# A change to a kernel

A Trainium2 kernel in Tile for eight cores. Each change is traced through the code before it is run; then its result is given, and at the end why.

## The inputs

From the reference program:

~~~python
D_MODEL = 1024
BATCH = 1
SEQ = 512
DEPTH = 1
ATTN_HEADS = 8
HEAD_DIM = 64
ATTN_WIDTH = ATTN_HEADS * HEAD_DIM
IDX_HEADS = 8
IDX_DIM = 64
TOPK_MAX = 256
Q_BLOCK = 128
POOL_WINDOWS = (2, 4, 8, 16)
POOL_GROUPS = len(POOL_WINDOWS)
POOL_WIDTH = D_MODEL - ATTN_WIDTH
POOL_GROUP_DIM = POOL_WIDTH // POOL_GROUPS
REL_BUCKETS = 32
REL_MAX_DIST = 128
N_GROUPS = 4
EXPERTS_PER_GROUP = 8
N_EXPERTS = N_GROUPS * EXPERTS_PER_GROUP
TOP_K_INNER = 2
D_EXPERT = 256
LN_EPS = 1e-5
DEEPNORM_ALPHA = (2 * DEPTH) ** 0.25
DEEPNORM_BETA = (8 * DEPTH) ** -0.25
Q_OFF = 0
K_OFF = Q_OFF + ATTN_WIDTH
V_OFF = K_OFF + ATTN_WIDTH
IQ_OFF = V_OFF + ATTN_WIDTH
IK_OFF = IQ_OFF + IDX_HEADS * IDX_DIM
IW_OFF = IK_OFF + IDX_DIM
P_OFF = IW_OFF + IDX_HEADS
IN_WIDTH = P_OFF + POOL_WIDTH
kernel_name = 'hybrid_dsa_pool_hmoe_deepnorm'
_drawn_inputs = setup_float32
def setup_float32(seed: int = 0) -> dict:
    key = jax.random.key(0)
    ks = jax.random.split(key, 17)
    nrm = lambda k, shape, s: jax.random.normal(k, shape, jnp.float32) * s
    col_scale = jnp.ones((IN_WIDTH,), jnp.float32).at[V_OFF:IQ_OFF].set(DEEPNORM_BETA)
    return {
        'x': nrm(ks[0], (BATCH, SEQ, D_MODEL), 1.0),
        'w_in': nrm(ks[1], (DEPTH, D_MODEL, IN_WIDTH), D_MODEL ** -0.5) * col_scale,
        'w_pool': nrm(ks[2], (DEPTH, POOL_GROUPS, POOL_GROUP_DIM, POOL_GROUP_DIM), POOL_GROUP_DIM ** -0.5),
        'pool_scale': 1.0 + nrm(ks[3], (DEPTH, POOL_WIDTH), 0.05),
        'w_out': nrm(ks[4], (DEPTH, D_MODEL, D_MODEL), D_MODEL ** -0.5) * DEEPNORM_BETA,
        'rel_bias': nrm(ks[5], (REL_BUCKETS, ATTN_HEADS), 0.5),
        'ln1_g': 1.0 + nrm(ks[6], (DEPTH, D_MODEL), 0.05),
        'ln1_b': nrm(ks[7], (DEPTH, D_MODEL), 0.02),
        'w_r1': nrm(ks[8], (DEPTH, D_MODEL, N_GROUPS), D_MODEL ** -0.5),
        'b_r1': nrm(ks[9], (DEPTH, N_GROUPS), 0.01),
        'w_r2': nrm(ks[10], (DEPTH, D_MODEL, N_EXPERTS), D_MODEL ** -0.5),
        'b_r2': nrm(ks[11], (DEPTH, N_EXPERTS), 0.01),
        'w_gate': nrm(ks[12], (DEPTH, N_EXPERTS, D_MODEL, D_EXPERT), D_MODEL ** -0.5),
        'w_up': nrm(ks[13], (DEPTH, N_EXPERTS, D_MODEL, D_EXPERT), D_MODEL ** -0.5),
        'w_down': nrm(ks[14], (DEPTH, N_EXPERTS, D_EXPERT, D_MODEL), D_EXPERT ** -0.5) * DEEPNORM_BETA,
        'ln2_g': 1.0 + nrm(ks[15], (DEPTH, D_MODEL), 0.05),
        'ln2_b': nrm(ks[16], (DEPTH, D_MODEL), 0.02),
    }
def setup_float32(seed=0):
    import zlib
    import numpy as np
    out = dict(_drawn_inputs(seed))
    spreads = {}
    factors = {'pool_scale': 3.225, 'rel_bias': 2.778, 'b_r1': 29.891, 'b_r2': 8.0, 'ln2_b': 2.861}
    for name, (base, spread) in spreads.items():
        noise = np.random.default_rng([zlib.crc32(name.encode()), seed]).standard_normal(out[name].shape)
        drawn = base * np.exp(spread * noise) if base else spread * noise
        out[name] = __import__('jax').numpy.asarray(drawn.astype(out[name].dtype))
    for name, factor in factors.items():
        out[name] = (out[name] * factor).astype(out[name].dtype)
    return out
def setup_inputs():
    return {k: jnp.asarray(v).astype(jnp.bfloat16) for k, v in setup_float32(0).items()}
~~~

## The kernel

This version passes the check below. Parts that the changes do not touch are left out, as marked.

~~~python
import math
from statistics import NormalDist
import ml_dtypes
import numpy as np
import concourse.bass as bass
from concourse import mybir
from concourse.libnrt import PhysicalAddress, get_dma_mask_from_physical, logical_to_physical_core_id
F = mybir.ActivationFunctionType
A = mybir.AluOpType
X = mybir.AxisListType.X
BF = mybir.dt.bfloat16
F32 = mybir.dt.float32
U32 = mybir.dt.uint32
I32 = mybir.dt.int32
ENG = mybir.EngineType
NEG = -1.0e30
LOW = -(2.0 ** 127)
ALPHA = 2.0 ** 0.25
EPS = 1e-5
GROUP = [list(range(8))]
CAP = 64
NIT = 4
def input_shard_spec():
    c = ("core_a", "core_b", "hbm")
    return {
        "x": (None, c, None),
        "w_gate": (None, c, None, None),
        "w_up": (None, c, None, None),
        "w_down": (None, c, None, None),
    }
def _rel_bucket(n):
    n = np.maximum(n, 0)
    nf = np.maximum(n, 1).astype(np.float32)
    large = 16 + (np.log(nf / np.float32(16)) / np.float32(math.log(8.0)) * np.float32(16)).astype(np.int32)
    large = np.minimum(large, 31)
    return np.where(n < 16, n, large)
def _consts():
    bf = ml_dtypes.bfloat16
    ident = np.eye(128, dtype=np.float32)
# ... lines 40 to 47 left out
    quad = np.tile(np.eye(32, dtype=np.float32), (4, 4)) / 1024.0
# ... lines 49 to 89 left out
def kernel(tc, ins, outs):
    nc = tc.nc
    PE, V, S, G = nc.tensor, nc.vector, nc.scalar, nc.gpsimd
# ... lines 93 to 98 left out
    tab_d = nc.dram_tensor("tab_scratch", [8, 1024], BF)
# ... lines 100 to 104 left out
        engines={ENG.PE, ENG.Activation, ENG.DVE, ENG.SP}
    ):
        def sb(name, shape, dt=BF, tag=None):
            return sp.tile(shape, dt, name=name, tag=tag or name)
        def ps(shape, dt=F32, tag="b"):
            return pp.tile(shape, dt, name="bank", tag=tag, bufs={"b": 3, "L": 4, "w": 1}[tag])
# ... lines 111 to 113 left out
        def warm(n, w=256):
            for _ in range(n * 512 // w):
                PE.matmul(p_warm[:, 0:w], lhsT=wz[:, 0:128], rhs=wz[:, 0:w], start=True, stop=True)
        def fill(n):
            for _ in range(n):
                PE.matmul(p_warm[:, 0:128], lhsT=wz[:, 0:128], rhs=wz[:, 0:128], start=True, stop=True)
# ... lines 120 to 122 left out
        ident = idd[:, 0:128]
# ... lines 124 to 148 left out
        wgu = sb("wgu", [128, 4, 2, 8, 256])
        wd = sb("wd", [128, 4, 2, 1024])
        loads = []
        def load(o, i, depth=3):
            d = nc.sync.dma_start(out=o, in_=i, allow_slow_non_contiguous=True)
            if len(loads) >= depth:
                tc.add_manual_dep(
                    d.ins, loads[-depth].ins.name,
                    mybir.DependencyInfo(mybir.DependencyClass.Sync, mybir.DependencyReason.DATA),
                    reason="bounded queue depth",
                )
            loads.append(d)
            return d
        def gated(d, gate):
            tc.add_manual_dep(
                d.ins, gate.ins.name,
                mybir.DependencyInfo(mybir.DependencyClass.Sync, mybir.DependencyReason.DATA),
                reason="exchange first",
            )
        V.memset(rbx[:], NEG)
        nc.sync.dma_start(out=xin[:], in_=xs_in[:, :])
        S.dma_start(out=idd[:], in_=id_d[:, :])
# ... lines 171 to 175 left out
        S.dma_start(out=row[:], in_=row_d[bass.ds(S.partition_id(), 1), :, :].rearrange("o p f -> (o p) f"))
# ... lines 177 to 217 left out
        S.dma_start(out=ohc[:], in_=oh_d[:, :])
        S.dma_start(out=rbx[0:32, :], in_=ins["rel_bias"][:, :])
# ... lines 220 to 234 left out
        ) as cc:
# ... lines 236 to 251 left out
            def iq_mm(h, p_iq, k0, k1):
                for k in range(k0, k1):
                    for j in (2 * h, 2 * h + 1):
                        PE.matmul(p_iq[:, j - 2 * h, :], lhsT=w_iq[:, k, j * 128:(j + 1) * 128], rhs=xd[:, k, 0, :], start=(k == 0 and j == 2 * h), stop=(k == 7), skip_group_check=True)
            def iq_copy(h, p_iq):
                jj = slice(2 * h, 2 * h + 2)
                V.tensor_copy(iqblk[0:64, jj, 0:64], p_iq[0:64])
                return V.tensor_copy(iqblk[64:128, jj, 64:128], p_iq[64:128])
            p_iq = [ps([128, 2, 64], tag="L") for _ in range(2)]
# ... lines 261 to 272 left out
            fill(4)
            cc.wait_inc(s_ik, i1, acquire=[ikA[:]])
            relu = sb("relu", [128, 4, 512])
            def dots(j):
                p_d = ps([128, 512], tag="L")
                PE.matmul(p_d[:], lhsT=iqblk[:, j, :], rhs=ikA[:], start=True, stop=True)
                return p_d
# ... lines 280 to 305 left out
            G.tensor_tensor(sig[:], mv[:, 1:2], halfc[:], op=A.pow)
            V.scalar_tensor_tensor(t[:], mv[:, 0:1], row[:, 0:1], row[:, 2:3], op0=A.mult, op1=A.add)
            cc.wait_inc(s_x, i2, acquire=[xA[:]])
            tok4 = (pidP % 2) * 256
            win0 = (pidP // 4 + (pidP + 2) // 8) * 128
            PE.matmul(p_s[:], lhsT=ident, rhs=caus[:], start=False, stop=True, skip_group_check=True)
            xb = sb("xb", [128, 512])
            S.activation(xb[:], p_s[:], F.Copy)
            p_k = ps([128, 256], tag="L")
            for k in range(8):
                PE.matmul(p_k[:], lhsT=wk[:, k, :], rhs=xA[:, k, bass.ds(tok4, 256)], start=(k == 0), stop=(k == 7))
            S.activation(ks[:], p_k[:], F.Copy)
            i3 = cc.remote_dma_broadcast_einops(kA[:], ks[:], remote_sem=s_k, repeat="R p f -> S p R f")
            off = 448 - pid * 64 + (pid // 4 + (pid + 2) // 8) * 128
            def toep(head0, nh, step):
                base = tab_d[head0:head0 + 1, bass.ds(off, 256)]
                return bass.AP(tensor=base.tensor, offset=base.offset, ap=[[1, 64], [step * 1024, nh], [1, 256]])
            wo_k = [4, 5, 6, 7, 0, 1, 2, 3]
            def wo_load(n, depth=3):
                for _ in range(n):
                    k = wo_k.pop(0)
                    load(w_o[:, k, :], wout[:, k, :], depth)
# ... lines 328 to 335 left out
            p_q = ps([64, 512], tag="L")
            for k in range(8):
                PE.matmul(p_q[:], lhsT=wq[:, k, :], rhs=xA[:, k, :], start=(k == 0), stop=(k == 7))
            S.activation(qs[:], p_q[:], F.Copy, scale=0.125)
            i3q = cc.remote_dma_broadcast_einops(qA[:], qs[:], remote_sem=s_q, rearrange="R p (S f) -> S p R f")
            p_vu = ps([128, 4, 128])
            for tt in range(4):
                for k in range(8):
                    PE.matmul(p_vu[:, tt, :], lhsT=xA[:, k, tt * 128:(tt + 1) * 128], rhs=wvu[:, k, :, :].rearrange("p a f -> p (a f)"), start=(k == 0), stop=(k == 7))
            vs_done = S.activation(vs[:], p_vu[:, :, 0:64], F.Copy)
            S.activation(us[:], p_vu[:, :, 64:128], F.Copy)
            warm(3)
            i4 = cc.remote_dma_broadcast_einops(vA[:], vs[:].rearrange("p t f -> p (t f)"), remote_sem=s_v, repeat="R p f -> S p R f")
            def gated_wo(n, gate):
                n0 = len(loads)
                wo_load(n)
                gated(loads[n0], gate)
            junk = sb("junk", [128, 512])
            cnt = sb("cnt", [128, NIT + 1], F32)
            tm = sb("tm", [128, 1], F32)
            V.scalar_tensor_tensor(t[:], sig[:], row[:, 1:2], t[:], op0=A.mult, op1=A.add)
            V.tensor_scalar(dn[:], row[:, 4:4 + NIT], sig[:], None, op0=A.mult)
            for n in range(NIT):
                c = cnt[:, n:n + 1]
                V.tensor_scalar(junk[:], xb[:], t[:], 0.0, op0=A.is_ge, op1=A.add, accum_out=c)
                V.scalar_tensor_tensor(tm[:], dn[:, n:n + 1], -121.0, t[:], op0=A.mult, op1=A.add)
                V.scalar_tensor_tensor(t[:], c, dn[:, n:n + 1], tm[:], op0=A.mult, op1=A.add)
            ind = sb("ind", [128, 512], F32)
            m = sb("m", [128, 1], F32)
# ... lines 365 to 370 left out
            bad = sb("bad", [128, 2], F32)
            V.tensor_scalar(ind[:], p_s[:], t[:], 0.0, op0=A.is_ge, op1=A.add, accum_out=c)
            V.scalar_tensor_tensor(y[:], ind[:], LOW, p_s[:], op0=A.mult, op1=A.add)
            V.tensor_tensor(m[:], row[:, 3:4], c, op=A.subtract)
            V.max(v8[:, 0:8], y[:])
            V.tensor_scalar(pen[:], row[:, 10:26], m[:], LOW, op0=A.is_ge, op1=A.mult)
            V.tensor_scalar(bad[:, 0:1], m[:], 16.5, None, op0=A.is_gt)
            V.scalar_tensor_tensor(v8b[:, 0:8], v8[:, 0:8], LOW / 2, pen[:, 0:8], op0=A.max, op1=A.add)
            V.scalar_tensor_tensor(bad[:, 1:2], m[:], -0.5, bad[:, 0:1], op0=A.is_lt, op1=A.add)
            p_fl = ps([1, 1])
            PE.matmul(p_fl[:], lhsT=bad[:, 1:2], rhs=onec[:], start=True, stop=True)
            fl = sb("fl", [1, 1], I32)
            S.activation(fl[:], p_fl[:], F.Copy)
            p_pl = ps([64, 4, 128])
            for o in range(4):
                PE.matmul(p_pl[:, o, :], lhsT=us[:, o, :], rhs=band[:, 0 if o == 0 else 1, :], start=True, stop=(o == 0))
                if o:
                    PE.matmul(p_pl[:, o, :], lhsT=us[:, o - 1, :], rhs=band[:, 2, :], start=False, stop=True)
            cc.wait_inc(s_q, i3q, acquire=[qA[:]])
            for a in range(2):
                pr = slice(a * 64, a * 64 + 64)
                S.activation(qblk[pr, :, a * 64:a * 64 + 64], qA[:].rearrange("p (j a) f -> p a j f", a=2)[:, a], F.Copy)
            V.match_replace(ind[:], v8b[:, 0:8], y[:], LOW)
            V.max(v8[:, 8:16], ind[:])
            V.scalar_tensor_tensor(v8b[:, 8:16], v8[:, 8:16], LOW / 2, pen[:, 8:16], op0=A.max, op1=A.add)
            V.match_replace(y[:], v8b[:, 8:16], ind[:], LOW)
            fv = nc.values_load(fl[0:1, 0:1], engines=(ENG.DVE,), min_val=0, max_val=128)
            V.tensor_scalar(mb[:], y[:], -1.0e38, NEG, op0=A.is_gt, op1=A.mult)
            p_sc = ps([128, 4])
            for g in range(4):
                PE.matmul(p_sc[:, g:g + 1], lhsT=psrow[0:1, g * 128:(g + 1) * 128], rhs=ones[0:1, 0:1], start=True, stop=True)
            pls_done = S.activation(pls[:], p_pl[:].rearrange("p a b -> p (a b)"), F.Copy)
            i5 = cc.remote_dma_broadcast_einops(plA[:], pls[:], remote_sem=s_pl, rearrange="R p (S f) -> S p R f")
            G.iota(cf[:, 0:64], [[1, CAP]], base=-4096, channel_multiplier=0, allow_small_or_imprecise_dtypes=True)
            G.iota(cf[:, 64:72], [[CAP, 8]], base=CAP, channel_multiplier=0, allow_small_or_imprecise_dtypes=True)
            S.activation(pscale[:], p_sc[:], F.Copy)
            oA = sb("oA", [128, 2, 8, 256])
            gated(G.memset(oA[:], 0.0), pls_done)
            def small(o, i):
                nc.sync.dma_start(out=o, in_=i, allow_slow_non_contiguous=True)
            def spread(j, n):
                base = ins[n][0:1, :]
                small(gq[:, j, :], bass.AP(tensor=base.tensor, offset=base.offset, ap=[[256, 4], [0, 32], [1, 256]]))
# ... lines 414 to 422 left out
            for e in range(4):
                for m, n in ((0, "w_gate"), (1, "w_up")):
                    src = ins[n][0][e].rearrange("(k p) n -> p k n", p=128)
                    for h in range(2):
                        moe_loads.append((wgu[:, e, m, 4 * h:4 * h + 4], src[:, 4 * h:4 * h + 4]))
            for h in range(2):
                for e in range(4):
                    src = ins["w_down"][0][e].rearrange("(k p) n -> p k n", p=128)
                    moe_loads.append((wd[:, e, :, h * 512:(h + 1) * 512], src[:, :, h * 512:(h + 1) * 512]))
            def moe_load(n, gate=None):
                for _ in range(n):
                    d = load(*moe_loads.pop(0), depth=4)
                    if gate is not None:
                        gated(d, gate)
            moe_load(1)
# ... lines 438 to 443 left out
            p_l = [ps([128, 512], tag="L") for _ in range(4)]
            warm(4)
            cc.wait_inc(s_k, i3, acquire=[kA[:]])
            for j in range(4):
                PE.matmul(p_l[j][:], lhsT=qblk[:, j, :], rhs=kA[:, 2 * j:2 * j + 2, :].rearrange("p t f -> p (t f)"), start=True, stop=False, skip_group_check=True)
                PE.matmul(p_l[j][:, bass.ds(win0, 256)], lhsT=jrev, rhs=bias[:, j, :], start=False, stop=True, skip_group_check=True)
            cc.wait_inc(s_v, i4, acquire=[vA[:]])
            cc.wait_inc(s_pl, i5, acquire=[plA[:]])
        catT = sb("catT", [128, 8, 64])
        with tc.If(fv > 0):
            m8 = sb("m8", [128, 8], F32)
            V.tensor_copy(y[:], p_s[:])
# ... lines 456 to 459 left out
            V.tensor_scalar(y[:], y[:], -1.0e38, NEG, op0=A.is_gt, op1=A.mult)
            V.tensor_tensor(mb[:], y[:], ind[:], op=A.add)
        lg = sb("lg", [128, 4, 512], F32)
        P = sb("P", [128, 4, 512])
# ... lines 464 to 467 left out
        PT = sb("PT", [128, 4, 4, 128])
        def soft1(j):
            V.tensor_tensor_reduce(lg[:, j, :], p_l[j][:], mb[:], -1.0, 3.0e38, A.add, A.min, nmax[:, j:j + 1])
            S.activation(P[:, j, :], lg[:, j, :], F.Exp, scale=-1.0, bias=nmax[:, j:j + 1], accum_out=den[:, j:j + 1])
        def soft2(*js):
            for j in js:
                V.reciprocal(rden[:, j:j + 1], den[:, j:j + 1])
            for j in js:
                V.tensor_scalar(dg[:, j, :], ident, rden[:, j:j + 1], None, op0=A.mult)
        def trans(j):
            p_t = ps([128, 4, 128], tag="L")
            for tt in range(4):
                PE.matmul(p_t[:, tt, :], lhsT=P[:, j, tt * 128:(tt + 1) * 128], rhs=dg[:, j, :], start=True, stop=True)
            return p_t
        def evac(j, p_t, dve):
            if dve:
                V.tensor_copy(PT[:, j], p_t[:])
            else:
                S.activation(PT[:, j], p_t[:], F.Copy)
        def pv(j, tag="b"):
            p_av = ps([128, 64], tag=tag)
            for a in range(2):
                h = 2 * j + a
                for tt in range(4):
                    PE.matmul(p_av[a * 64:a * 64 + 64, :], lhsT=vA[:, h, tt * 64:(tt + 1) * 64], rhs=PT[:, j, tt, a * 64:a * 64 + 64], start=(tt == 0), stop=(tt == 3), skip_group_check=True)
            return p_av
        def cat(j, p_av, dve):
            if dve:
                V.tensor_copy(catT[:, j, :], p_av[:])
            else:
                S.activation(catT[:, j, :], p_av[:], F.Copy)
        def oproj(j):
            for hf in range(2):
                PE.matmul(p_o[hf * 64:hf * 64 + 64, :], lhsT=catT[:, j, :], rhs=w_o[:, j, hf * 512:(hf + 1) * 512], start=False, stop=(j == 3), skip_group_check=True)
        for j in range(3):
            soft1(j)
# ... lines 504 to 508 left out
        V.tensor_tensor(catT[:, 4:8, :], p_m[:], pscale[:].unsqueeze(2).to_broadcast([128, 4, 64]), op=A.mult)
        V.tensor_scalar(dg[:, 0, :], ident, rden[:, 0:1], None, op0=A.mult)
        soft1(3)
        p_o = ps([128, 512])
        def pool_o(k, first=False):
            for hf in range(2):
                PE.matmul(p_o[hf * 64:hf * 64 + 64, :], lhsT=catT[:, k, :], rhs=w_o[:, k, hf * 512:(hf + 1) * 512], start=first, stop=False, skip_group_check=True)
        fill(14)
        pool_o(4, True)
# ... lines 518 to 523 left out
        t2 = trans(2)
        evac(0, t0, False)
        soft2(3)
        evac(1, t1, True)
        t3 = trans(3)
        evac(2, t2, False)
        evac(3, t3, True)
        a0 = pv(0)
        cat(0, a0, False)
        a1 = pv(1)
        cat(1, a1, False)
        a2 = pv(2, "L")
        cat(2, a2, False)
        S.preload_act_table(F.Sqrt)
        oproj(0)
# ... lines 539 to 541 left out
        p_gb = [ps([128, 512], tag="L") for _ in range(2)]
        def spread_gb(j):
            for hf in range(2):
                PE.matmul(p_gb[j][hf * 64:hf * 64 + 64, :], lhsT=ones[0:1, 0:64], rhs=gb[0:1, j, hf * 512:(hf + 1) * 512], start=True, stop=True, skip_group_check=True)
        oproj(2)
        oproj(3)
        p_v1 = ps([128, 1])
        PE.matmul(p_v1[:], lhsT=onesf[:], rhs=epsr[:, 1:2], start=True, stop=False)
        spread_gb(0)
        G.tensor_copy(wr[:, :, :, 0:4], wr1[:])
        G.tensor_copy(wr[:, :, :, 8:40], wr2[:])
        def ln_a(res, parts, w, mat, nm, wn=0):
            yy = sb("yy" + nm, [128, w], F32)
            sq = sb("sq" + nm, [128, w])
            n = len(parts)
            st = sb("st" + nm, [128, 2 * n], F32)
            p_st = ps([128, 2])
            warm(wn)
            PE.matmul(p_st[:], lhsT=onesf[:], rhs=epsr[:], start=True, stop=False)
            for h, p_y in enumerate(parts):
                hs = slice(h * w // n, (h + 1) * w // n)
                V.scalar_tensor_tensor(yy[:, hs], res[:, hs], ALPHA, p_y, op0=A.mult, op1=A.add, accum_out=st[:, 2 * h:2 * h + 1])
                S.activation(sq[:, hs], yy[:, hs], F.Square, accum_out=st[:, 2 * h + 1:2 * h + 2])
                PE.matmul(p_st[:], lhsT=mat, rhs=st[:, 2 * h:2 * h + 2], start=False, stop=(h == n - 1))
            return yy, p_st
        def ln_b(yy, p_st, w, g, nm):
            nv = sb("nv" + nm, [128, 1], F32)
            sd = sb("sd" + nm, [128, 1], F32)
            u1 = sb("u1" + nm, [128, w], F32)
            V.tensor_scalar(nv[:], p_st[:, 0:1], p_st[:, 0:1], p_st[:, 1:2], op0=A.mult, op1=A.subtract)
            S.activation(sd[:], nv[:], F.Sqrt, scale=-1.0)
            V.scalar_tensor_tensor(u1[:], yy[:], p_st[:, 0:1], g, op0=A.subtract, op1=A.mult)
            return sd, u1
        def ln_c(sd, u1, b, o):
            V.reciprocal(sd[:], sd[:])
            return V.scalar_tensor_tensor(o, u1[:], sd[:], b, op0=A.mult, op1=A.add)
        hb = sb("hb", [128, 512])
        yy = sb("yy1", [128, 512], F32)
# ... lines 580 to 584 left out
        p_mu = ps([128, 1])
        hv = [slice(0, 256), slice(256, 512)]
        for h in range(2):
            V.scalar_tensor_tensor(yy[:, hv[h]], xr[:, hv[h]], ALPHA, p_o[:, hv[h]], op0=A.mult, op1=A.add, accum_out=st[:, h:h + 1])
            PE.matmul(p_mu[:], lhsT=pairm[:], rhs=st[:, h:h + 1], start=(h == 0), stop=(h == 1))
        S.activation(sq[:, hv[0]], yy[:, hv[0]], F.Square, accum_out=st[:, 2:3])
        V.scalar_tensor_tensor(sq[:, hv[1]], yy[:, hv[1]], 1.0, yy[:, hv[1]], op0=A.mult, op1=A.mult, accum_out=st[:, 3:4])
        for h in range(2):
            PE.matmul(p_v1[:], lhsT=pairm[:], rhs=st[:, 2 + h:3 + h], start=False, stop=(h == 1))
        V.tensor_copy(nv[:, 1:2], p_mu[:])
        V.scalar_tensor_tensor(u1[:], yy[:], p_mu[:, 0:1], p_gb[0][:], op0=A.subtract, op1=A.mult)
        V.tensor_scalar(nv[:, 0:1], p_mu[:], nv[:, 1:2], p_v1[:, 0:1], op0=A.mult, op1=A.subtract)
        S.activation(sd[:], nv[:, 0:1], F.Sqrt, scale=-1.0)
        spread_gb(1)
        warm(6)
        S.preload_act_table(F.Exp)
        hb_done = ln_c(sd, u1, p_gb[1][:], hb[:])
        hA = sb("hA", [128, 4, 1024], tag="w_iq")
        cA = sb("cA", [128, 4, 4])
        recv = sb("recv", [128, 2, 2, 1024], tag="xA")
        yp = sb("yp", [128, 4, 1024], tag="w_o")
        with tc.collective(replica_groups=GROUP, shared_outs=[hA[:], cA[:], recv[:], oA[:]], sems=9) as cc:
            s_h0, s_h1, s_c = cc.sems[0:3]
            s_y, s_o = cc.sems[3:7], cc.sems[7:9]
            j0 = cc.remote_dma_broadcast_einops(hA[:, :, 0:512], hb[0:64, :], remote_sem=s_h0, repeat="R (t i) f -> S (R i) t f", sizes=dict(t=4, i=16))
            j1 = cc.remote_dma_broadcast_einops(hA[:, :, 512:1024], hb[64:128, :], remote_sem=s_h1, repeat="R (t i) f -> S (R i) t f", sizes=dict(t=4, i=16))
            hT = sb("hT", [128, 2, 4, 64])
            p_h = ps([128, 4, 128], BF)
            for k in range(4):
                PE.transpose(p_h[:, k, :], hb[:].rearrange("p (j k) -> p k j", k=4)[:, k, :], ident)
            hT_done = V.tensor_copy(hT[:].rearrange("p h c t -> p c h t"), p_h[:].rearrange("p c (h t) -> p c h t", h=2))
            moe_load(1, hT_done)
            p_r = ps([64, 40])
            PE.matmul(p_r[:], lhsT=ones[0:1, 0:64], rhs=br[:], start=True, stop=False)
            for k in range(8):
                PE.matmul(p_r[:], lhsT=hT[:, k // 4, k % 4, :], rhs=wr[:, k // 4, k % 4, :], start=False, stop=(k == 7))
            hbq = sb("hbq", [128, 2, 256])
            warm(4)
            p_hq = ps([128, 2, 256])
            for half in range(2):
                for cq in range(4):
                    h0 = (cq // 2) * 64 + half * 32
                    PE.matmul(p_hq[cq * 32:cq * 32 + 32, half, :], lhsT=ident[:, h0:h0 + 32], rhs=hb[:, (cq % 2) * 256:(cq % 2) * 256 + 256], start=(half == 0), stop=True, skip_group_check=True, tile_position=(0, cq * 32))
            warm(6)
            V.tensor_reduce(top1[:, 0:1], p_r[:, 0:4], axis=X, op=A.max)
            gmr = sb("gmr", [64, 8], F32)
            V.match_replace(gmr[:], top1[:], p_r[:, 0:8], LOW)
            ngm = sb("ngm", [64, 1], F32)
            V.tensor_scalar(ngm[:], top1[:, 0:1], -1.0, None, op0=A.mult)
            gpen = sb("gpen", [64, 4], F32)
            V.tensor_scalar(gpen[:], gmr[:, 0:4], LOW / 2, NEG, op0=A.is_gt, op1=A.mult)
            lsel = sb("lsel", [64, 32], F32)
            V.tensor_tensor(lsel[:].rearrange("p (g e) -> p g e", g=4), p_r[:, 8:40].rearrange("p (g e) -> p g e", g=4), gpen[:].unsqueeze(2).to_broadcast([64, 4, 8]), op=A.add)
            eg = sb("eg", [64, 4], F32)
            seg = sb("seg", [64, 1], F32)
# ... lines 640 to 642 left out
            nem = sb("nem", [64, 1], F32)
            V.tensor_scalar(nem[:], em[:, 0:1], -1.0, None, op0=A.mult)
            V.tensor_copy(top2[:, 0:2], em[:, 0:2])
            rseg = sb("rseg", [64, 1], F32)
# ... lines 647 to 650 left out
            E = sb("E", [64, 32], F32)
            S.activation(E[:], lsel[:], F.Exp, bias=nem[:])
            S.preload_act_table(F.Silu)
            S.activation(hbq[:], p_hq[:], F.Copy)
            S.activation(quadm[:], cbf[:, 256:384], F.Copy)
            mrk = sb("mrk", [64, 32], F32)
            V.match_replace(mrk[:], top2[:], lsel[:], LOW)
# ... lines 658 to 665 left out
            spread(1, "ln2_b")
            j2 = cc.remote_dma_broadcast_einops(cA[:], cmb[:], remote_sem=s_c, rearrange="R (t i) (S e) -> S (R i) t e", sizes=dict(t=4, i=16, e=4))
            cc.wait_inc(s_h0, j0, acquire=[hA[:, :, 0:512]])
            cc.wait_inc(s_h1, j1, acquire=[hA[:, :, 512:1024]])
            cc.wait_inc(s_c, j2, acquire=[cA[:]])
            msk = sb("msk", [128, 4, 4])
            V.tensor_scalar(msk[:], cA[:], 0.0, None, op0=A.is_gt)
            p_ca = ps([128, 2, 4])
            p_cb = ps([128, 3, 4])
            p_c = [p_ca[:, 0, :], p_ca[:, 1, :], p_cb[:, 0, :], p_cb[:, 1, :], p_cb[:, 2, :]]
            for tt in range(4):
                for tp in range(tt + 1):
                    PE.matmul(p_c[tt], lhsT=strict if tp == tt else ones, rhs=msk[:, tp, :], start=(tp == 0), stop=(tp == tt))
            for tp in range(4):
                PE.matmul(p_c[4], lhsT=ones, rhs=msk[:, tp, :], start=(tp == 0), stop=(tp == 3))
            posf = sb("posf", [128, 4, 4], F32)
            mx = sb("mx", [1, 1], F32)
            nj = sb("nj", [1, 8], F32)
            nxf = sb("nxf", [1, 1], F32)
            nxi = sb("nxi", [1, 1], I32)
            D = sb("D", [128, 4, 4, CAP])
            xg = sb("xg", [128, 8, 4 * CAP])
            wsl = sb("wsl", [128, 2], F32)
            DT = sb("DT", [128, 2, 4, 128])
            ys = sb("ys", [128, 2, 1024])
            sg = [sb("sg%d" % e, [128, 2, CAP], F32) for e in range(4)]
            aT = [sb("aT%d" % e, [128, 2, CAP]) for e in range(4)]
            yx = sb("yx", [128, 4, 1024], tag="lg")
            small_ops = [
                lambda: None,
                lambda: V.tensor_reduce(mx[:], p_cb[0:1, 2, :], axis=X, op=A.max),
                lambda: V.tensor_scalar(nj[:], thr[0:1, :], mx[:], 0.0, op0=A.is_lt, op1=A.add, accum_out=nxf[:]),
                lambda: V.tensor_scalar(nxi[:], nxf[:], 4.0, None, op0=A.mult),
            ]
            for tt in range(4):
                V.tensor_tensor(D[:, tt], iota.unsqueeze(1).to_broadcast([128, 4, CAP]), p_c[tt].unsqueeze(2).to_broadcast([128, 4, CAP]), op=A.is_equal)
                small_ops[tt]()
            V.tensor_copy(posf[:, 0:2], p_ca[:])
            V.tensor_copy(posf[:, 2:4], p_cb[:, 0:2])
            def gather(kks, acts):
                p_gs = [ps([128, 2, 4 * CAP], tag="L") for _ in kks]
                for tt in range(4):
                    for kk, p_g in zip(kks, p_gs):
                        for b in range(2):
                            k = kk * 2 + b
                            PE.matmul(p_g[:, b, :], lhsT=hA[:, tt, k * 128:(k + 1) * 128], rhs=D[:, tt].rearrange("p e c -> p (e c)"), start=(tt == 0 and b == 0), stop=(tt == 3), skip_group_check=True)
                for kk, p_g, act in zip(kks, p_gs, acts):
                    if act:
                        S.activation(xg[:, kk * 2:kk * 2 + 2, :], p_g[:], F.Copy)
                    else:
                        V.tensor_copy(xg[:, kk * 2:kk * 2 + 2, :], p_g[:])
            gather((0, 1), (True, True))
            nx = nc.values_load(nxi[0:1, 0:1], engines=(ENG.PE, ENG.Activation, ENG.DVE, ENG.Pool, ENG.SP), min_val=0, max_val=32)
            D2 = sb("D2", [128, 4, CAP])
            Dw = sb("Dw", [128, 4, CAP])
            xr2 = sb("xr2", [CAP, 1024], tag="plA")
            xg2 = sb("xg2", [128, 8, CAP], tag="kA")
            DT2 = sb("DT2", [CAP, 4, 128], tag="P")
            ys2 = sb("ys2", [CAP, 1024], tag="relu")
            sg2 = sb("sg2", [CAP, 256], F32)
            ar2 = sb("ar2", [CAP, 256])
            aT2 = sb("aT2", [128, 2, CAP])
            def gate_up(e):
                p_f = ps([128, 2, 2, CAP], tag="L")
                for mm in range(2):
                    for f in range(2):
                        for k in range(8):
                            PE.matmul(p_f[:, mm, f, :], lhsT=wgu[:, e, mm, k, f * 128:(f + 1) * 128], rhs=xg[:, k, e * CAP:(e + 1) * CAP], start=(k == 0), stop=(k == 7))
                S.activation(sg[e][:], p_f[:, 0], F.Silu)
                V.tensor_tensor(aT[e][:], sg[e][:], p_f[:, 1], op=A.mult)
            def down():
                for hf in range(2):
                    for pr in range(2):
                        p_y = ps([128, 512])
                        for a in range(2):
                            e = pr * 2 + a
                            for f in range(2):
                                PE.matmul(p_y[a * 64:a * 64 + 64, :], lhsT=aT[e][:, f, :], rhs=wd[:, e, f, hf * 512:(hf + 1) * 512], start=(f == 0), stop=(f == 1), skip_group_check=True)
                        if pr:
                            V.tensor_scalar(ys[:, pr, hf * 512:(hf + 1) * 512], p_y[:], wsl[:, pr:pr + 1], None, op0=A.mult)
                        else:
                            S.activation(ys[:, pr, hf * 512:(hf + 1) * 512], p_y[:], F.Copy, scale=wsl[:, pr:pr + 1])
            def combine(tts, hf):
                p_ys = [ps([128, 512], tag="L") for _ in tts]
                order = [(pr, a) for pr in range(2) for a in range(2)]
                if tts[0] or hf:
                    order = [(pr, a) for a in range(2) for pr in range(2)]
                for pr, a in order:
                        tt, p_y = tts[a], p_ys[a]
                        PE.matmul(p_y[:], lhsT=DT[:, pr, tt, :], rhs=ys[:, pr, hf * 512:(hf + 1) * 512], start=(pr == 0), stop=(pr == 1))
                for tt, p_y in zip(tts, p_ys):
                    o = yp[:, tt, hf * 512:(hf + 1) * 512]
                    if tt % 2:
                        V.tensor_copy(o, p_y[:])
                    else:
                        S.activation(o, p_y[:], F.Copy)
            gather((2, 3), (False, True))
            p_w = ps([128, 2, 4])
            for pr in range(2):
                for tt in range(4):
                    PE.matmul(p_w[:, pr, :], lhsT=D[:, tt, 2 * pr:2 * pr + 2, :].rearrange("p e c -> p (e c)"), rhs=cA[:, tt, :], start=(tt == 0), stop=(tt == 3))
            for pr in range(2):
                for a in range(2):
                    S.activation(wsl[a * 64:a * 64 + 64, pr:pr + 1], p_w[a * 64:a * 64 + 64, pr, 2 * pr + a:2 * pr + a + 1], F.Copy)
            for pr in range(2):
                p_t = ps([128, 4, 128], BF)
                for tt in range(4):
                    PE.transpose(p_t[:, tt, :], D[:, tt, 2 * pr:2 * pr + 2, :].rearrange("p e c -> p (e c)"), ident)
                V.tensor_copy(DT[:, pr], p_t[:])
            nxv = nc.values_load(nxi[0:1, 0:1], engines=(ENG.DVE,), min_val=0, max_val=32)
            for e in range(4):
                gate_up(e)
            down()
            with tc.If(nx > 0):
                V.memset(yx[:], 0.0)
                with tc.For_i(0, nx) as i:
                    e = i % 4
                    pe = posf[:, :, bass.ds(e, 1)]
                    V.tensor_scalar(pe, pe, -float(CAP), None, op0=A.add)
                    V.tensor_tensor(D2[:], iota.unsqueeze(1).to_broadcast([128, 4, CAP]), pe.to_broadcast([128, 4, CAP]), op=A.is_equal)
                    V.tensor_tensor(Dw[:], D2[:], cA[:, :, bass.ds(e, 1)].to_broadcast([128, 4, CAP]), op=A.mult)
                    for hf in range(2):
                        p_g = ps([CAP, 512])
                        for tt in range(4):
                            PE.matmul(p_g[:], lhsT=D2[:, tt, :], rhs=hA[:, tt, hf * 512:(hf + 1) * 512], start=(tt == 0), stop=(tt == 3))
                        V.tensor_copy(xr2[:, hf * 512:(hf + 1) * 512], p_g[:])
                    p_t = ps([128, 8, CAP], BF)
                    for k in range(8):
                        PE.transpose(p_t[:, k, :], xr2[:, k * 128:(k + 1) * 128], ident[0:CAP, 0:CAP])
                    V.tensor_copy(xg2[:], p_t[:])
                    p_f = ps([CAP, 2, 256])
                    for mm in range(2):
                        for k in range(8):
                            PE.matmul(p_f[:, mm, :], lhsT=xg2[:, k, :], rhs=wgu[:, bass.ds(e, 1), mm, k, :].rearrange("p o f -> p (o f)"), start=(k == 0), stop=(k == 7))
                    S.activation(sg2[:], p_f[:, 0, :], F.Silu)
                    V.tensor_tensor(ar2[:], sg2[:], p_f[:, 1, :], op=A.mult)
                    p_t = ps([128, 2, CAP], BF)
                    for f in range(2):
                        PE.transpose(p_t[:, f, :], ar2[:, f * 128:(f + 1) * 128], ident[0:CAP, 0:CAP])
                    V.tensor_copy(aT2[:], p_t[:])
                    p_t = ps([CAP, 4, 128], BF)
                    for tt in range(4):
                        PE.transpose(p_t[:, tt, :], Dw[:, tt, :], ident)
                    V.tensor_copy(DT2[:], p_t[:])
                    for hf in range(2):
                        hs = slice(hf * 512, (hf + 1) * 512)
                        p_y = ps([CAP, 512])
                        for f in range(2):
                            PE.matmul(p_y[:], lhsT=aT2[:, f, :], rhs=wd[:, bass.ds(e, 1), f, hs].rearrange("p o f -> p (o f)"), start=(f == 0), stop=(f == 1))
                        V.tensor_copy(ys2[:, hs], p_y[:])
                        for tt in range(4):
                            p_y = ps([128, 512])
                            PE.matmul(p_y[:], lhsT=DT2[:, tt, :], rhs=ys2[:, hs], start=True, stop=True)
                            V.tensor_tensor(yx[:, tt, hs], p_y[:], yx[:, tt, hs], op=A.add)
            for half in range(2):
                tp = slice(2 * half, 2 * half + 2)
                for hf in range(2):
                    hs = slice(hf * 512, (hf + 1) * 512)
                    combine((2 * half, 2 * half + 1), hf)
                    with tc.If(nxv > 0):
                        V.tensor_tensor(yp[:, tp, hs], yp[:, tp, hs], yx[:, tp, hs], op=A.add)
                    jy = cc.remote_dma_broadcast_einops(
                        recv[:, half, :, hs], yp[:, tp, hs], remote_sem=s_y[2 * half + hf],
                        rearrange="R (S i) t f -> S (R i) t f", sizes=dict(i=16))
                    cc.wait_inc(s_y[2 * half + hf], jy, acquire=[recv[:, half, :, hs]])
            ob = sb("ob", [128, 2, 256])
            S.preload_act_table(F.Sqrt)
            def z_sum(half):
                p_z = ps([128, 256])
                for cq in range(4):
                    for t in range(2):
                        PE.matmul(p_z[cq * 32:cq * 32 + 32, :], lhsT=cbf[:, 384 + t * 32:416 + t * 32], rhs=recv[:, half, t, cq * 256:cq * 256 + 256], start=(t == 0), stop=(t == 1), skip_group_check=True, tile_position=(0, cq * 32))
                return p_z
            args = []
            for half in range(2):
                p_z = z_sum(half)
                args.append(ln_a(hbq[:, half], [p_z[:]], 256, quadm[:], "2%d" % half))
                if half == 0:
                    args[0] = ln_b(*args[0], 256, gq[:, 0, :], "20")
            ln_c(*args[0], gq[:, 1, :], ob[:, 0])
            args[1] = ln_b(*args[1], 256, gq[:, 0, :], "21")
            ln_c(*args[1], gq[:, 1, :], ob[:, 1])
            for arm in tc.SwitchCoreId([ENG.Pool], n=128):
                me = arm.logical
                first = me - me % 8
                phys = [logical_to_physical_core_id(first + r, arm.node_id_4, trn_type="TRN2") for r in range(8)]
                masks = [get_dma_mask_from_physical(q, phys[0]) for q in phys]
                to = PhysicalAddress.from_phys(phys[0], node_id=arm.node_id_4)
                for half in range(2):
                    cc.remote_dma(oA[:, half, me % 8], ob[:, half], remote_sem=s_o[half], pid=to.pnc, routing_id=to.rid, dma_engine_mask=masks[me % 8])
                if me % 8 == 0:
                    for half in range(2):
                        cc.wait_inc(s_o[half], sum(bin(q).count("1") for q in masks), acquire=[oA[:, half]])
        ov = out.rearrange("(r h t) (c f) -> h c t r f", r=8, h=2, c=4)
        for half in range(2):
            for cq in range(4):
                (nc.sync if cq % 2 else S).dma_start(out=ov[half, cq], in_=oA[cq * 32:cq * 32 + 32, half])
~~~

## The check

Each version is built for the chip and then run in the instruction-level simulator with its race detector on. The run must end, and the outputs must be finite and agree with the reference within bounds. A version can fail by a data race, a semaphore race, a deadlock, NaN or inf, wrong values, a read of memory that it has not written, or a refusal by the build. The simulator fills memory that was never written with NaN and refuses most reads of bytes that still belong to an earlier tile. Tile gives a tile its slot at its first write; tiles of one tag take their slots in the order in which the code first writes them, while other ready work may be reordered; a deadlock over slots is found when the kernel is built. The race detector takes semaphore waits and drains, with what follows from them, as order. Queue order serves between TensorE's matmuls and transposes, except in the row-tile case below; on another engine it does not order a compute instruction's write after an earlier compute instruction's read, whatever the distance. It also counts as data races, when nothing orders them, two engines on one PSUM bank and 32-partition quadrant, reads included; two matmuls from different row tiles of one tiling mode into one bank and quadrant; and two Pool instructions in which different Q7 cores both read or both write the same 16 partitions, the cores being counted from each operand's start partition. A wait on an engine's compute instruction covers its earlier compute instructions. Most reads of SBUF or PSUM bytes last written under another tensor's name are refused, padding included.

## Change 1, to the kernel above

~~~diff
--- before.py
+++ after.py
@@ -733,9 +733,8 @@
                             PE.matmul(p_f[:, mm, f, :], lhsT=wgu[:, e, mm, k, f * 128:(f + 1) * 128], rhs=xg[:, k, e * CAP:(e + 1) * CAP], start=(k == 0), stop=(k == 7))
                 S.activation(sg[e][:], p_f[:, 0], F.Silu)
                 V.tensor_tensor(aT[e][:], sg[e][:], p_f[:, 1], op=A.mult)
-            def down():
-                for hf in range(2):
-                    for pr in range(2):
+            def down(*parts):
+                    for hf, pr in parts:
                         p_y = ps([128, 512])
                         for a in range(2):
                             e = pr * 2 + a
@@ -745,21 +744,26 @@
                             V.tensor_scalar(ys[:, pr, hf * 512:(hf + 1) * 512], p_y[:], wsl[:, pr:pr + 1], None, op0=A.mult)
                         else:
                             S.activation(ys[:, pr, hf * 512:(hf + 1) * 512], p_y[:], F.Copy, scale=wsl[:, pr:pr + 1])
-            def combine(tts, hf):
-                p_ys = [ps([128, 512], tag="L") for _ in tts]
-                order = [(pr, a) for pr in range(2) for a in range(2)]
-                if tts[0] or hf:
-                    order = [(pr, a) for a in range(2) for pr in range(2)]
-                for pr, a in order:
-                        tt, p_y = tts[a], p_ys[a]
-                        PE.matmul(p_y[:], lhsT=DT[:, pr, tt, :], rhs=ys[:, pr, hf * 512:(hf + 1) * 512], start=(pr == 0), stop=(pr == 1))
-                for tt, p_y in zip(tts, p_ys):
+            acc = {}
+            def mix(tt, hf, pr):
+                if pr == 0:
+                    acc[tt, hf] = ps([128, 512], tag="L")
+                p_y = acc[tt, hf]
+                PE.matmul(p_y[:], lhsT=DT[:, pr, tt, :], rhs=ys[:, pr, hf * 512:(hf + 1) * 512], start=(pr == 0), stop=(pr == 1))
+                if pr == 1:
                     o = yp[:, tt, hf * 512:(hf + 1) * 512]
                     if tt % 2:
                         V.tensor_copy(o, p_y[:])
                     else:
                         S.activation(o, p_y[:], F.Copy)
-            gather((2, 3), (False, True))
+            def send(half, hf):
+                tp = slice(2 * half, 2 * half + 2)
+                hs = slice(hf * 512, (hf + 1) * 512)
+                with tc.If(nxv > 0):
+                    V.tensor_tensor(yp[:, tp, hs], yp[:, tp, hs], yx[:, tp, hs], op=A.add)
+                return cc.remote_dma_broadcast_einops(
+                    recv[:, half, :, hs], yp[:, tp, hs], remote_sem=s_y[2 * half + hf],
+                    rearrange="R (S i) t f -> S (R i) t f", sizes=dict(i=16))
             p_w = ps([128, 2, 4])
             for pr in range(2):
                 for tt in range(4):
@@ -775,7 +779,7 @@
             nxv = nc.values_load(nxi[0:1, 0:1], engines=(ENG.DVE,), min_val=0, max_val=32)
             for e in range(4):
                 gate_up(e)
-            down()
+            down((0, 0), (0, 1), (1, 0))
             with tc.If(nx > 0):
                 V.memset(yx[:], 0.0)
                 with tc.For_i(0, nx) as i:
@@ -817,17 +821,28 @@
                             p_y = ps([128, 512])
                             PE.matmul(p_y[:], lhsT=DT2[:, tt, :], rhs=ys2[:, hs], start=True, stop=True)
                             V.tensor_tensor(yx[:, tt, hs], p_y[:], yx[:, tt, hs], op=A.add)
+            for tt, pr in ((0, 0), (1, 0), (0, 1), (1, 1)):
+                mix(tt, 0, pr)
+            down((1, 1))
+            jy = {}
+            jy[0, 0] = send(0, 0)
+            mix(0, 1, 0)
+            mix(1, 1, 0)
+            mix(2, 0, 0)
+            mix(2, 0, 1)
+            mix(0, 1, 1)
+            mix(1, 1, 1)
+            jy[0, 1] = send(0, 1)
+            mix(3, 0, 0)
+            mix(3, 0, 1)
+            jy[1, 0] = send(1, 0)
+            for tt in (2, 3):
+                for pr in range(2):
+                    mix(tt, 1, pr)
+            jy[1, 1] = send(1, 1)
             for half in range(2):
-                tp = slice(2 * half, 2 * half + 2)
                 for hf in range(2):
-                    hs = slice(hf * 512, (hf + 1) * 512)
-                    combine((2 * half, 2 * half + 1), hf)
-                    with tc.If(nxv > 0):
-                        V.tensor_tensor(yp[:, tp, hs], yp[:, tp, hs], yx[:, tp, hs], op=A.add)
-                    jy = cc.remote_dma_broadcast_einops(
-                        recv[:, half, :, hs], yp[:, tp, hs], remote_sem=s_y[2 * half + hf],
-                        rearrange="R (S i) t f -> S (R i) t f", sizes=dict(i=16))
-                    cc.wait_inc(s_y[2 * half + hf], jy, acquire=[recv[:, half, :, hs]])
+                    cc.wait_inc(s_y[2 * half + hf], jy[half, hf], acquire=[recv[:, half, :, hf * 512:(hf + 1) * 512]])
             ob = sb("ob", [128, 2, 256])
             S.preload_act_table(F.Sqrt)
             def z_sum(half):
~~~

### Trace

1. The hunks, in the diff's order.
 - Hunk 1: `down()` becomes `down(*parts)`. It touches `p_y` (tag "b"), `aT`, `wd`, `ys`, `wsl`.
 - Hunk 2: `combine` becomes `mix(tt, hf, pr)` with a dict `acc` of "L" banks. It touches `DT`, `ys`, `yp`.
 - Hunk 2, next: the line `gather((2, 3), (False, True))` is a minus line. It touches `hA`, `D`, two "L" banks and part of `xg`.
 - Hunk 2, last: `send(half, hf)` holds the DVE `If` on `yp` and the broadcast into `recv` with `s_y[2 * half + hf]`.
 - Hunk 3: `down((0, 0), (0, 1), (1, 0))` is called before the overflow loop.
 - Hunk 4: `mix`, `down((1, 1))` and `send` are interleaved, and the four `cc.wait_inc` calls come last.

2. `down`. The first call makes (hf 0, pr 0), (hf 0, pr 1), (hf 1, pr 0), and the second makes (1, 1). Together these are the four pairs of the old double loop, so all four quarters of `ys`, `[:, pr, hf*512:...]`, are written once. Each `p_y` is [128, 512] fp32, which is 2048 bytes or one bank. It is filled by a = 0 into partitions 0 to 63 and a = 1 into 64 to 127, with f = 0 starting and f = 1 stopping. The two halves are different quadrants, and the Trainium skill's PSUM page says a start clears bits only over the bank and the quadrants written, so a = 1 leaves a = 0 intact. That closes `down` itself.

3. `mix` against the data it reads. `mix(0, 0, 0)` reads `ys[:, 0, 0:512]`, and `mix(0, 0, 1)` reads `ys[:, 1, 0:512]`. Both come from the first `down` call. `mix(0, 1, 0)` and `mix(1, 1, 0)` read `ys[:, 0, 512:1024]`, made by (1, 0) in that same call. `mix(0, 1, 1)` reads `ys[:, 1, 512:1024]`, made by `down((1, 1))`, which the code places before it. The reads of `ys` are thus all preceded by a write of the same quarter, and Tile turns each into a semaphore.

4. Do the "L" slots deadlock? There are four.
 - First writes after the four `gate_up` tiles run acc(0,0), acc(1,0), acc(0,1), acc(1,1), acc(2,0), acc(3,0), acc(2,1), acc(3,1).
 - acc(0,0) and acc(1,0) are stopped and evacuated before `down((1, 1))`, with no dependence on later tiles.
 - The fullest point is acc(2,0) opening while acc(0,1) and acc(1,1) are still open. That makes three open banks, and acc(2,0) takes the fourth position or the slot freed by acc(0,0).
 - acc(0,1) needs `down((1, 1))`, whose `p_y` uses tag "b" with three slots, where no earlier "b" tile stays open. `p_w` and the two `p_t` are evacuated before.
 - At the end acc(2,1) opens and closes before acc(3,1).
 No tile needs a slot held by something that waits for it, so no cycle forms. Each open accumulator sits in a bank of its own, so one group's start cannot clear another's bits.

5. `send`. `send(0, 0)` follows the evacuations of (0, 0) and (1, 0). `send(0, 1)` follows `mix(0, 1, 1)` and `mix(1, 1, 1)`. `send(1, 0)` follows (2, 0) and (3, 0). `send(1, 1)` follows the final loop. Each covers `yp[:, tp, hs]` for the two tt values written. `nxv` is assigned by `nc.values_load` before the first call, so the closure resolves. No accumulator is open across any `If`: at `send(0, 1)` acc(2,0) has already stopped and been copied.

6. Semaphores. The index `2 * half + hf` gives 0, 1, 2, 3, each used by one send and by one wait with `jy[half, hf]`. Each wait acquires the slice `recv[:, half, :, hf * 512:(hf + 1) * 512]` that its send fills. Moving the waits behind all sends leaves every `recv` slice acquired before `z_sum`, which comes later. No count is shared, so no wait can be met by another send's increments.

7. The removed gather. Does another line write the rest of `xg`? The allocation is `xg = sb("xg", [128, 8, 4 * CAP])`. `gather` writes `xg[:, kk * 2:kk * 2 + 2, :]` for each kk. The surviving call `gather((0, 1), (True, True))` gives kk = 0, which is k 0 and 1, and kk = 1, which is k 2 and 3. The removed call gave kk = 2 and 3, which are k 4 to 7. The plus lines hold no `gather`. Between the allocation and the last use no lines are left out, and `xg2` is a different tile with tag "kA". Nothing else names `xg` as an output, so columns k = 4..7 have no writer.

8. The reader. `gate_up(e)` is still called for e = 0..3 with `for k in range(8)` and `rhs=xg[:, k, e * CAP:(e + 1) * CAP]`. For e = 0, mm = 0, f = 0 the trips k = 0 to 3 read gathered data. At k = 4 the matmul takes `xg[:, 4, 0:64]`, 64 bf16 elements on each of 128 partitions, never written. The middle and last trips, e = 2 and e = 3 at k = 7, read the same kind of bytes at columns 128:192 and 192:256. This is independent of routing, since `gate_up` runs unconditionally.

9. Could the build stop it, or a later line hide it? The tile `xg` has a first write, so it gets a slot and the later reads have dependencies only on the first half. If the read were let through, the simulator's NaN would reach `p_f`, `F.Silu`, `aT`, `ys`, then `yp` and `recv`. No mask removes it, because multiplying NaN by a zero in `DT` stays NaN.

10. Weighing. The reordered mixing, the slots, the semaphores and the waits all hold up. The one fault is certain on every schedule and every core: the second half of `xg` is read without having been written. The first thing met is that read by the matmul at k = 4 of `gate_up(0)`, with NaN as its consequence. The forecast is a failure by a read of never-written memory, with NaN on the way as the nearest alternative label.

Verdict before the run: it reads memory that it has not written, or goes out of bounds (chance of passing: 2 in 100).

### Result

The version deadlocked.

~~~text
concourse.bass_interp.DeadlockException: Deadlock detected!
Tile aT2_968 (needed by I-1162, BassTileConditionalBlock from kernel.py::783) is waiting for a slot of tag 'aT2' (without tag= or offset=, a tile's tag is its name) of pool 's' (bufs=1); all of that tag's slots are held by aT2_914.
If the tiles on a line above must be live at the same time, raise bufs= for their tag or give some of them another tag.
Core 0, ins I-1263, InstMatmult from kernel.py::752 deadlocked waiting for instruction I-1162, BassTileConditionalBlock from kernel.py::783 to start in instruction I-1263
Core 0, ins I-1265, InstMatmult from kernel.py::752 deadlocked waiting for instruction I-1263, InstMatmult from kernel.py::752 to start in instruction I-1265
Core 0, ins I-1266, InstMatmult from kernel.py::752 deadlocked waiting for instruction I-1263, InstMatmult from kernel.py::752 to start in instruction I-1266
Core 0, ins I-1267, InstActivation from kernel.py::758 deadlocked waiting for instruction I-1266, InstMatmult from kernel.py::752 to complete in instruction I-1267
Core 0, ins I-1267, InstActivation from kernel.py::758 deadlocked waiting for instruction I-1162, BassTileConditionalBlock from kernel.py::783 to start in instruction I-1267
Core 0, ins I-1269, InstTensorCopy from kernel.py::756 deadlocked waiting for instruction I-1
~~~

## Trying a fix

`aT2_968`, needed by I-1162, the `tc.If(nx > 0)` block at 783, waits for tag `aT2`, whose one slot `aT2_914` holds. Both come from equal names: `sb("aT%d" % e, ...)` makes "aT2" at e = 2, and the overflow tile is "aT2" too. All readers of `aT[2]` once preceded the block; the change moved `down((1, 1))`, which reads `aT[2]`, behind it. The block waits for that read while later work, such as I-1263 at 752, waits for the block. The message is cut. The overflow tile needs a slot free beforehand: `aT[0]` has equal size and its last reader is `down` part (1, 0). "sg2" is likewise shared, but `sg[2]` is finished in `gate_up`. The gather missing in steps 7 and 8 also returns.

~~~diff
--- before.py
+++ after.py
@@ -725,5 +725,5 @@
             sg2 = sb("sg2", [CAP, 256], F32)
             ar2 = sb("ar2", [CAP, 256])
-            aT2 = sb("aT2", [128, 2, CAP])
+            aT2 = sb("aT2", [128, 2, CAP], tag="aT0")
             def gate_up(e):
                 p_f = ps([128, 2, 2, CAP], tag="L")
@@ -765,4 +765,5 @@
                     recv[:, half, :, hs], yp[:, tp, hs], remote_sem=s_y[2 * half + hf],
                     rearrange="R (S i) t f -> S (R i) t f", sizes=dict(i=16))
+            gather((2, 3), (False, True))
             p_w = ps([128, 2, 4])
             for pr in range(2):
~~~

`aT[0]` is read only by parts (0, 0) and (1, 0), both before the block, so its slot frees without the block, and no space is added. The restored gather writes k = 4 to 7 of `xg` before `gate_up`, closing the NaN source that the deadlock hid. The remaining risk is another fault behind the build stop, in the interleaved accumulators or the late waits; the four slots and separate counts speak against it. Chance of passing: 88 in 100.

The patched version passed the check.

The patched version passed, which bears out the slot cycle and the two hunks together; neither hunk ran alone, and nothing ran on a chip. The patch cures the fault for the check and keeps the interleaving. The overflow `aT2` had no slot of its own before either, since it shared that of `aT[2]`; its writes now wait for the last reads of `aT[0]`, already placed before the block. The restored gather takes back one removed line. A tag of its own, or another name, would be another place to mend.

## Why change 1 failed

The rule that decides the case is that tiles of one tag share its slots, and that `sb` takes the tag from the name (`tag=tag or name`). A conditional block is scheduled as one unit, so a slot needed inside it has to be freed by work that does not wait for the block. Before the change, one call `down()` placed ahead of `with tc.If(nx > 0)` made the last reads of every `aT[e]`, and so the shared tag did no harm.

The restored gather answers to a second rule, that bytes have to be written before they are read. The deadlock stopped the build before any such read, so no run reported it.

On a chip. The build stops while the instructions are being ordered, so no program exists and nothing reaches a chip.

The trace in hindsight. Step 4 went wrong: "No tile needs a slot held by something that waits for it, so no cycle forms." It counted only the PSUM tags "L" and "b". It never asked which SBUF tiles stay live across `with tc.If(nx > 0)` now that `down((1, 1))` reads `aT[2]` after it. Its claim that acc(0,0) and acc(1,0) are evacuated "with no dependence on later tiles" fails too, since the `mix` matmuls wait for the block and the block waits for a later read.

Step 2 checked the four pairs of `down` but not the lifetime of what they read, and step 9 never asked whether the build would finish. Step 10's claim that the slots hold up is therefore false, and so are its "one fault" and its claim that the read of `xg` is the first thing met: the deadlock came first, at the build.

Steps 7 and 8 named a second fault, the lost `gather((2, 3), (False, True))`. It is real in the printed code but was never reached; what it would have reported is not run. The patched version restores that call.

To carry over. When a change moves a tile's last read past a conditional block, list the tags of tiles first written inside that block and compare them, with generated names such as `"aT%d" % e` expanded, against the tiles now live across it.
